# A change to a kernel

A Trainium2 kernel in raw Bass. Each change is traced through the code before it is run; then its result is given, and at the end why.

## The inputs

From the reference program:

~~~python
D_MODEL = 2048
BATCH = 1
SEQ = 256
DEPTH = 1
HEAD_DIM = 128
N_FOX_HEADS = 8
N_MOBA_HEADS = 8
FOX_WIDTH = N_FOX_HEADS * HEAD_DIM
MOBA_WIDTH = N_MOBA_HEADS * HEAD_DIM
MIX_WIDTH = FOX_WIDTH + MOBA_WIDTH
FOX_Q_BLOCK = 128
MOBA_BLOCK = 256
MOBA_TOPK = 3
MOBA_Q_CHUNK = 32
REL_BUCKETS = 32
REL_MAX_DIST = 128
N_GROUPS = 4
EXPERTS_PER_GROUP = 4
N_EXPERTS = N_GROUPS * EXPERTS_PER_GROUP
EXPERT_TOPK = 2
D_EXPERT = 512
EPS = 1e-6
NEG = -1e30
kernel_name = 'hymba_fox_moba_hmoe_layer'
_drawn_inputs = setup_inputs
def setup_inputs(seed: int = 0) -> dict:
    key = jax.random.key(seed)
    ks = jax.random.split(key, 20)
    f32 = jnp.float32
    L = DEPTH
    nrm = jax.random.normal
    x = nrm(ks[0], (BATCH, SEQ, D_MODEL), f32)
    attn_norm_g = 1.0 + 0.02 * nrm(ks[1], (L, D_MODEL), f32)
    w_qkv = nrm(ks[2], (L, D_MODEL, 3 * MIX_WIDTH), f32) * D_MODEL ** -0.5
    w_fg = nrm(ks[3], (L, D_MODEL, N_FOX_HEADS), f32) * (0.1 * D_MODEL ** -0.5)
    w_in = jnp.concatenate([w_qkv, w_fg], axis=-1)
    b_forget = 4.0 + 0.5 * nrm(ks[4], (L, N_FOX_HEADS), f32)
    fox_out_norm_g = 1.0 + 0.02 * nrm(ks[5], (L, FOX_WIDTH), f32)
    moba_out_norm_g = 1.0 + 0.02 * nrm(ks[6], (L, MOBA_WIDTH), f32)
    rel_bias = 0.5 * nrm(ks[7], (N_MOBA_HEADS, REL_BUCKETS), f32)
    w_out = nrm(ks[8], (L, MIX_WIDTH, D_MODEL), f32) * MIX_WIDTH ** -0.5
    ffn_norm_g = 1.0 + 0.02 * nrm(ks[9], (L, D_MODEL), f32)
    w_group_router = nrm(ks[10], (L, D_MODEL, N_GROUPS), f32) * D_MODEL ** -0.5
    b_group_router = 0.01 * nrm(ks[11], (L, N_GROUPS), f32)
    w_expert_router = nrm(ks[12], (L, D_MODEL, N_GROUPS, EXPERTS_PER_GROUP), f32) * D_MODEL ** -0.5
    b_expert_router = 0.01 * nrm(ks[13], (L, N_GROUPS, EXPERTS_PER_GROUP), f32)
    w_gate = nrm(ks[14], (L, N_EXPERTS, D_MODEL, D_EXPERT), f32) * D_MODEL ** -0.5
    w_up = nrm(ks[15], (L, N_EXPERTS, D_MODEL, D_EXPERT), f32) * D_MODEL ** -0.5
    w_down = nrm(ks[16], (L, N_EXPERTS, D_EXPERT, D_MODEL), f32) * D_EXPERT ** -0.5
    final_norm_g = 1.0 + 0.02 * nrm(ks[17], (D_MODEL,), f32)
    return {'x': x, 'attn_norm_g': attn_norm_g, 'w_in': w_in, 'b_forget': b_forget,
            'fox_out_norm_g': fox_out_norm_g, 'moba_out_norm_g': moba_out_norm_g, 'rel_bias': rel_bias,
            'w_out': w_out, 'ffn_norm_g': ffn_norm_g, 'w_group_router': w_group_router,
            'b_group_router': b_group_router, 'w_expert_router': w_expert_router,
            'b_expert_router': b_expert_router, 'w_gate': w_gate, 'w_up': w_up, 'w_down': w_down,
            'final_norm_g': final_norm_g}
def setup_inputs(seed=0):
    import zlib
    import numpy as np
    out = dict(_drawn_inputs(seed))
    spreads = {}
    factors = {'fox_out_norm_g': 11.647,
     'moba_out_norm_g': 11.44,
     'b_group_router': 27.175,
     'b_expert_router': 62.211,
     'final_norm_g': 7.968,
     'ffn_norm_g': 8.0}
    for name, (base, spread) in spreads.items():
        noise = np.random.default_rng([zlib.crc32(name.encode()), seed]).standard_normal(out[name].shape)
        drawn = base * np.exp(spread * noise) if base else spread * noise
        out[name] = jnp.asarray(drawn.astype(out[name].dtype))
    for name, factor in factors.items():
        out[name] = (out[name] * factor).astype(out[name].dtype)
    return out
~~~

## The kernel

This version passes the check below. Parts that the changes do not touch are left out, as marked.

~~~python
from contextlib import ExitStack
import numpy as np
import concourse.bass as bass
from concourse import mybir
ALU = mybir.AluOpType
ACT = mybir.ActivationFunctionType
AX = mybir.AxisListType
F32 = mybir.dt.float32
F32R = mybir.dt.float32r
I32 = mybir.dt.int32
P = 128
T = 256
HALF = T // P
D = 2048
KD = D // P
HD = 128
HEADS = 16
FOX = 8
GROUP_H = 4
HEAD_GROUPS = HEADS // GROUP_H
NE = 16
F = 512
KF = F // P
CAP = 64
PAIRS = NE // 2
# ... lines 26 to 28 left out
NEG = -1e30
BUCKETS = 32
SCALE = HD ** -0.5
# ... lines 32 to 37 stand in the diff
SLOTS_QKV = 3 * KD // KPS
SLOTS_IN = HEAD_GROUPS * SLOTS_QKV
SLOTS_OUT = (D // 512) * KD // KPS
SLOTS_PAIR = 2 * (2 * KD // KPS + KF * D // SLOT)
SLOTS_PASS = PAIRS * SLOTS_PAIR
N_HALVES = 2 * (SLOTS_IN + SLOTS_OUT)
SPLITS = 4
HALF_SLOT = SLOT // 2
assert SLOTS_QKV % RING == 0 and 2 * SLOTS_PAIR % MOE_RING == 0
COLS, C_N = {}, 0
for _name, _n in (("gT", 3 * KD), ("relT", HEADS), ("onehot", 384), ("ident", P), ("tri", P), ("ones", P),
                  ("strict", P), ("window", CAP), ("ramp", 4), ("steps", 4), ("wf", KD * FOX + 24),
                  ("wr", KD * (NG + NE) + 12), ("bf", HALF * FOX), ("rb", HALF * (NG + NE)), ("add4", NG + NE)):
# ... lines 51 to 54 left out
def small_table(i):
# ... lines 56 to 70 left out
    put("gT", gains.reshape(3 * KD, P).T)
    put("wf", i["w_in"][0, :, 3 * D:].reshape(KD, P, FOX).transpose(1, 0, 2))
    routers = np.concatenate([i["w_group_router"][0], i["w_expert_router"][0].reshape(D, NE)], 1)
    put("wr", routers.reshape(KD, P, NG + NE).transpose(1, 0, 2))
# ... lines 75 to 91 left out
def layer(nc, x_in, xT_in, small_in, w_in, w_out, w_gate, w_up, w_down, g_final, out):
    ctx = ExitStack()
    with ctx:
        def sem(name):
            return ctx.enter_context(nc.semaphore(name))
# ... lines 97 to 109 left out
        extra = sb("extra", [P, 4, SLOT])
        gfin = sb("gfin", [P, D])
        sg = sb("sg", [P, F])
        hid = sb("hid", [P, F])
        hidT = sb("hidT", [P, KF, P])
        pickD = sb("pickD", [P, HALF, 2 * CAP])
        pickW = sb("pickW", [P, HALF, 2 * CAP])
        y_sum = sb("y_sum", [P, HALF, D])
        early_a = sb("early_a", [P, 4, SLOT])
# ... lines 119 to 126 left out
        early_b = sb("early_b", [P, 2, SLOT])
        ring = sb("ring", [P, RING, SLOT])
# ... lines 129 to 134 left out
        xeT = heads[:, :].rearrange("p (k s) -> p k s", k=KD)
# ... lines 136 to 138 left out
        y_slots = rows[:, :]
        small = sb("small", [P, C_N])
        def of(name, rows_=P):
# ... lines 142 to 144 left out
        window, ramp, gT = of("window"), of("ramp"), of("gT")
# ... lines 146 to 151 left out
        pickWT = sb("pickWT", [P, T])
# ... lines 153 to 173 left out
        bank = [ctx.enter_context(nc.psum_tensor(f"bank{i}", [P, 512], F32)) for i in range(8)]
        xT_in_s = [sem(f"xT_loaded{c}") for c in range(4)]
        x_loaded, gfin_loaded = sem("x_loaded"), sem("gfin_loaded")
        first_half_in = sem("first_half_in")
        parts_ready = sem("parts_ready")
        parts_moved = sem("parts_moved")
        first_loaded, small_loaded = sem("first_loaded"), sem("small_loaded")
        slot_in = [sem(f"slot_in{s}") for s in range(RING)]
# ... lines 182 to 187 stand in the diff
        band_stored, c_stored, bias_loaded = sem("band_stored"), sem("c_stored"), sem("bias_loaded")
        bias_ready = sem("bias_ready")
        squares = sem("squares")
# ... lines 191 to 205 left out
        routed_pe, pass_ready = sem("routed_pe"), sem("pass_ready")
        y_begun = sem("y_begun")
        pickD_ready, pickW_ready = sem("pickD_ready"), sem("pickW_ready")
# ... lines 209 to 215 stand in the diff
        out_ready, out_stored = sem("out_ready"), sem("out_stored")
        window_ready = sem("window_ready")
        dve_step, act_step = sem("dve_step"), sem("act_step")
# ... lines 219 to 224 left out
        gT_cols = COLS["gT"].start
        OUT_ORDER = [(kind, cb, 2 * kind + j) for kind in range(2) for cb in range(4) for j in range(2)]
        GATHER_BANKS = (6, 7, 4, 5)
        LAST_BANKS = (0, 1, 6, 7)
# ... lines 229 to 240 stand in the diff
            def __init__(self, eng, own):
                self.eng, self.own, self.n = eng, own, 0
            def __call__(self, ins):
# ... lines 244 to 246 left out
        def half_block(n):
            s, part = divmod(n, 2)
            return s, s % RING, slice(part * HALF_SLOT, (part + 1) * HALF_SLOT)
        @block.sync
        def _(sp):
            def qkv_load(hg, s, first):
                b, j = divmod(s, KD // KPS)
                kind, half = divmod(hg, 2) if first else (hg // 2, hg % 2)
                col = kind * 3072 + half * 512 + b * 1024
                if not first or s >= RING:
                    sp.wait_ge(halves_split, 2 * (hg * SLOTS_QKV + s - RING + 1))
                sp.dma_start(ring[:, s % RING, :].rearrange("p (k n) -> p k n", k=KPS),
                             w_in_v[:, j, :, bass.ds(col, 512)]).then_inc(slot_in[s % RING], 16)
            sp.dma_start(small[:, 0:FIRST_COLS], small_in[:, 0:FIRST_COLS]).then_inc(first_loaded, 16)
            def xT_load(c):
                sp.dma_start(xT[:, 4 * c:4 * c + 4, :], xT_in[:, 4 * c:4 * c + 4, :]).then_inc(xT_in_s[c], 16)
            xT_load(0)
            for part, landed in enumerate((first_half_in, slot_in[0])):
                sp.dma_start(ring[:, 0, part * HALF_SLOT:(part + 1) * HALF_SLOT].rearrange("p (k n) -> p k n", k=2),
                             w_in_v[:, 0, 2 * part:2 * part + 2, 0:512]).then_inc(landed, 16)
# ... lines 267 to 271 left out
            sp.dma_start(small[:, FIRST_COLS:], small_in[:, FIRST_COLS:]).then_inc(small_loaded, 16)
            for s in range(3, SLOTS_QKV):
                qkv_load(0, s, True)
                if s == 4:
                    for h in range(HALF):
                        sp.dma_start(x[:, h, :], x_in[0, h * P:(h + 1) * P, :]).then_inc(x_loaded, 16)
# ... lines 278 to 294 stand in the diff
                sp.dma_start(ring[:, n % RING, :].rearrange("p (k n) -> p k n", k=KPS),
                             w_out_v[:, j, :, cb * 512:(cb + 1) * 512]).then_inc(slot_in[n % RING], 16)
# ... lines 297 to 317 stand in the diff
            sp.wait_ge(pass_ready, 1)
            passes = sp.value_load(n_pass[0:1, 0:1], min_val=1, max_val=T // CAP)
            with sp.If(passes > 1):
                with sp.Fori(1, passes) as p:
                    with sp.Fori(0, PAIRS // 2) as body:
                        body_loads(body, p * SLOTS_PASS + body * (2 * SLOTS_PAIR))
            for n in range(4):
                h, cols = n // 2, slice(n % 2 * (D // 2), (n % 2 + 1) * (D // 2))
                sp.wait_ge(out_ready, n + 1)
                sp.dma_start(out[0, h * P:(h + 1) * P, cols], x[:, h, cols]).then_inc(out_stored, 16)
            sp.wait_ge(out_stored, 16 * 4)
        @block.scalar
        def _(act):
            own = Own(act, act_step)
            for s in (exps_ready, gate_read, y_moved_act, t_moved):
                act.sem_inc(s, FREE)
# ... lines 334 to 336 left out
            def high(h, n):
# ... lines 338 to 341 left out
                else:
                    act.wait_ge(slot_in[at], 16 * (SLOTS_QKV // RING * h + s // RING + 1))
                if not (isinstance(h, int) and done < SPLITS):
                    act.wait_ge(halves_used, done - SPLITS + 1)
                nc.scalar.activation(w_hi[:, n % SPLITS, :], ring[:, at, cols], ACT.Copy).then_inc(halves_hi, 1)
            act.wait_ge(first_loaded, 16)
            for k in range(KD):
                if k % 4 == 0:
                    act.wait_ge(xT_in_s[k // 4], 16)
                nc.scalar.activation(hT_hi[:, k, :], xT[:, k, :], ACT.Copy,
                                     scale=gT[:, k:k + 1]).then_inc(hT_hi_ready, 1)
# ... lines 353 to 355 left out
            def attend(h, s):
                g = h - 1
                def turned(a):
                    act.wait_ge(t_full, FREE + 4 * g + a + 1)
                    act.wait_ge(pv_full, FREE + 4 * g + a)
                    nc.scalar.activation(prT[:, :], bank[7][:, 0:3 * P], ACT.Copy).then_inc(t_moved, 1)
                def exps(a):
                    act.wait_ge(nmx_ready, 4 * g + a + 1)
                    act.wait_ge(t_full, FREE + 4 * g + a)
# ... lines 365 to 368 left out
                def outputs(a):
                    n = 4 * g + a
                    act.wait_ge(pv_full, FREE + n + 1)
                    act.wait_ge(sq_added, 1 + n)
                    src = bank[4 + a % 2][:, 0:T]
                    nc.scalar.activation(oT_hi[:, bass.ds(n, 1), :].rearrange("p o t -> p (o t)"), src, ACT.Copy,
                                         scale=small[:, bass.ds(gT_cols + KD + n, 1)])
                    nc.scalar.activation(sq[:, :], src, ACT.Square).then_inc(o_hi_ready, 1)
# ... lines 377 to 382 left out
            def period(h, s, attending):
# ... lines 384 to 387 left out
                if s == SLOTS_QKV - 1:
                    act.wait_ge(halves_used, 2 * SLOTS_QKV * h + 2 * s + 2)
                    if attending:
                        act.wait_ge(pv_full, FREE + 4 * h)
# ... lines 392 to 408 left out
            with act.Fori(1, HEAD_GROUPS) as h:
# ... lines 410 to 418 left out
            def new_xT(cb):
                act.wait_ge(xt_full, 2 * cb + 1)
                nc.scalar.activation(newT[:, 4 * cb:4 * cb + 2, :], tokens_of(bank[XT_BANK[cb]][:, :]),
                                     ACT.Copy).then_inc(xt_moved_act, 1)
            for i in range(SLOTS_OUT):
                if i in (12, 14):
                    new_xT(i // 2 - 6)
                if 2 * i + 4 < 2 * SLOTS_OUT:
# ... lines 427 to 429 left out
                if 2 * i + 5 < 2 * SLOTS_OUT:
# ... lines 431 to 438 left out
            new_x(3)
            new_xT(3)
            root(4)
# ... lines 442 to 470 stand in the diff
                                     accum_out=ssq[:, 12 + n:13 + n]).then_inc(squares, 1)
                if n == 5:
                    root(5, slice(0, 1))
            root(6, slice(1, 2))
        @block.gpsimd
        def _(pool):
# ... lines 477 to 480 left out
            for w, n, gains in ((wf, FOX, gT[:, 0:KD]), (wr, NG + NE, gT[:, 2 * KD:3 * KD])):
                by_block = w[:, 0:KD * n].rearrange("p (k n) -> p k n", k=KD)
                nc.gpsimd.tensor_tensor(by_block, by_block, gains.unsqueeze(2).to_broadcast([P, KD, n]),
                                        ALU.mult).then_inc(wsmall_ready, 1)
# ... lines 485 to 494 left out
            def group_bias(g):
                pool.wait_ge(bias_loaded, 32 * (g + 1))
                if g:
                    pool.wait_ge(s_moved, FREE + 4 * g)
# ... lines 499 to 508 left out
            for n in range(HEADS):
                pool.wait_ge(o_hi_ready, n + 1)
                pool.wait_ge(sq_added, 1 + n)
                dst = sqs[:, n // FOX, :]
# ... lines 513 to 521 stand in the diff
            for s in (s_moved, y_moved_dve, hid_ready, pr_ready, o_moved):
                dve.sem_inc(s, FREE)
            def rsqrt(k, sums, width, row=None, cols=slice(0, 2), beside=None):
                nc.vector.tensor_scalar(ms[:, cols], sums, 1.0 / width, EPS, ALU.mult, ALU.add).then_inc(ms_ready, 1)
                if beside:
                    beside()
                dve.wait_ge(ms_ready, k)
                dve.wait_ge(sd_ready, k + (k > 4))
                guess, error = r0[:, cols], r1[:, cols]
                own(nc.vector.reciprocal(guess, sd[:, cols]))
                own(nc.vector.tensor_tensor(error, guess, guess, ALU.mult))
                own(nc.vector.tensor_tensor(error, error, ms[:, cols], ALU.mult))
                own(nc.vector.tensor_scalar(error, error, -0.5, 1.5, ALU.mult, ALU.add))
                own(nc.vector.tensor_tensor(rs[:, k - 1 if row is None else row, cols], guess, error, ALU.mult))
            def low(h, n):
# ... lines 537 to 539 left out
                ins = nc.vector.tensor_tensor(w_lo[:, n % SPLITS, :], ring[:, at, cols],
                                              w_hi[:, n % SPLITS, :].bitcast(F32), ALU.subtract)
                ins.then_inc(halves_split, 1)
            dve.wait_ge(small_pe, 1)
            nc.vector.tensor_copy(band, bank[7][0:HEADS, 0:384]).then_inc(small_dve, 1)
            for k in range(KD):
                dve.wait_ge(hT_hi_ready, k + 1)
                nc.vector.scalar_tensor_tensor(out=hT_lo[:, k, :], in0=xT[:, k, :], scalar=gT[:, k:k + 1],
                                               in1=hT_hi[:, k, :].bitcast(F32), op0=ALU.mult,
# ... lines 549 to 552 left out
            def attend(h, s, part):
                g = h - 1
                def scores(a):
# ... lines 556 to 558 left out
                    dve.wait_ge(exps_ready, FREE + 4 * g + a)
# ... lines 560 to 564 left out
                    dve.wait_ge(s_moved, FREE + 4 * g + a + 1)
# ... lines 566 to 568 left out
                def probs(a):
                    dve.wait_ge(exps_ready, FREE + 4 * g + a + 1)
                    nc.vector.reciprocal(rinv[:, :], rsum[:, :]).then_inc(pr_ready, 1)
                    dve.wait_ge(pr_ready, FREE + 2 * (4 * g + a) + 1)
# ... lines 573 to 589 left out
            def by_head(h, s, dst, first_bank, scale, moved):
                dve.wait_ge(halves_used, 2 * SLOTS_QKV * h + 2 * s)
                for n in range(2):
                    nc.vector.tensor_tensor(dst[:, 2 * n:2 * n + 2, :], tokens_of(bank[first_bank + n][:, :]),
                                            scale[:, :].unsqueeze(1).to_broadcast([P, 2, T]),
                                            ALU.mult).then_inc(moved, 1)
# ... lines 596 to 649 left out
            def add_out(kind, cb):
                i = OUT_ORDER.index((kind, cb, 2 * kind + 1))
                dve.wait_ge(halves_used, 2 * (SLOTS_IN + i + 1))
# ... lines 653 to 662 left out
            for i in range(SLOTS_OUT):
# ... lines 664 to 675 left out
                if i in (1, 8):
                    dve.wait_ge(sums_full, 1 + i // 8)
                    rsqrt(2 + i // 8, bank[5 if i == 1 else 7][:, 256:258], D // 2)
                    dve.sem_inc(sums_read, 1)
# ... lines 680 to 701 left out
            best1, best2, first = rt[:, :, 40:44], rt[:, :, 44:48], rt[:, :, 48:52]
# ... lines 703 to 709 left out
            dve.wait_ge(parts_ready, 1)
            nc.vector.tensor_copy(hid[:, 0:T], bank[4][:, 0:T]).then_inc(parts_moved, 1)
# ... lines 712 to 722 left out
            for h in range(HALF):
                last = nc.vector.scalar_tensor_tensor(
                    out=rt[:, h, 100:116], in0=rt[:, h, 68:84], scalar=NEG, in1=rt[:, h, 4:20], op0=ALU.mult,
# ... lines 726 to 729 left out
            step(TT(hit, hit, ramp44, ALU.mult))
            step(TR(first, hit, AX.X, ALU.max))
            step(TT(hot2, hit, per_group(first), ALU.is_equal))
            step(TT(hot1, hot1, hot2, ALU.add))
            TT(wide_mask, hot1, per_group(g_hot), ALU.mult).then_inc(small_dve, 1)
# ... lines 735 to 739 left out
            step(TT(exp_e, exp_e, per_group(e_sum), ALU.mult))
            step(TT(exp_e, exp_e, hot1, ALU.mult))
# ... lines 742 to 744 left out
            own(nc.vector.scalar_tensor_tensor(out=pos[:, :, 0:NE], in0=ranks, scalar=1.0, in1=mask[:, :, :],
                                               op0=ALU.add, op1=ALU.mult))
# ... lines 747 to 750 left out
            def pick(dst, pair, ready):
                for half in range(HALF):
                    for e in range(2):
                        n = 2 * pair + e
                        n = slice(n, n + 1) if isinstance(n, int) else bass.ds(n, 1)
                        weight = rs[:, 3, half:half + 1] if dst is pickD else comb[:, half, n]
                        last = nc.vector.tensor_scalar(dst[:, half, e * CAP:(e + 1) * CAP], window, pos[:, half, n],
                                                       weight, ALU.is_equal, ALU.mult)
                last.then_inc(ready, 1)
            pick(pickD, 0, pickD_ready)
            step(TR(e_sum, exp_e, AX.X, ALU.add))
            step(nc.vector.reciprocal(e_sum, e_sum))
            step(TT(e_sum, e_sum, g_hot, ALU.mult))
            step(TT(e_sum, e_sum, per_half(g_sum), ALU.mult))
            step(TT(weight, exp_e, per_group(e_sum), ALU.mult),
                 nc.vector.tensor_scalar(pos[:, :, NE:], pos[:, :, 0:2], -float(CAP), None, ALU.add))
# ... lines 767 to 806 stand in the diff
                dve.wait_ge(squares, HALF + 8 + 4 * (h + 1))
                own(nc.vector.tensor_reduce(ssq[:, 20 + h:21 + h], ssq[:, 12 + 4 * h:16 + 4 * h], AX.X, ALU.add))
            def finish(h, part):
                cols = slice(part * (D // 2), (part + 1) * (D // 2))
                nc.vector.scalar_tensor_tensor(out=x[:, h, cols], in0=y_sum[:, h, cols], scalar=rs[:, 4, h:h + 1],
                                               in1=gfin[:, cols], op0=ALU.mult, op1=ALU.mult).then_inc(out_ready, 1)
# ... lines 813 to 817 left out
            dve.wait_ge(gfin_loaded, 16)
# ... lines 819 to 821 left out
            finish(1, 0)
            finish(1, 1)
        @block.tensor
        def _(pe):
            for s in (pv_full, wt_full, t_full):
                pe.sem_inc(s, FREE)
            def split_product(dst, lhs, rhs, k, cols, rhs_of, first, last):
                hi, lo = lhs[0][:, k, cols], lhs[1][:, k, cols]
                nc.tensor.matmul(dst, hi, rhs_of(rhs[0]), start=first, stop=False)
                nc.tensor.matmul(dst, hi, rhs_of(rhs[1]), start=False, stop=False)
                return nc.tensor.matmul(dst, lo, rhs_of(rhs[0]), start=False, stop=last)
            def half_product(h, n, lhs, dst, k0, k_first, k_last):
                pe.wait_ge(halves_split, 2 * SLOTS_QKV * h + n + 1)
                for half in range(HALF):
                    for kk in range(2):
                        last = split_product(bank[dst + half][:, :], lhs, (w_hi, w_lo), k0 + kk,
# ... lines 838 to 840 left out
                last.then_inc(halves_used, 1)
            def narrow_product(dst, tokens, w, n, ks, first, last):
                for k in ks:
                    quad = slice(k % 4 * QUAD, (k % 4 + 1) * QUAD)
                    ins = nc.tensor.matmul(dst[quad, 0:T], w[:, k * n:k * n + QUAD], tokens[:, k, :],
                                           start=k < first + 4, stop=k > last - 4)
                return ins
            def add_quarters(dst, parts, n):
                for half in range(HALF):
                    ins = nc.tensor.matmul(dst[:, half * QUAD:half * QUAD + n], parts[:, half * P:(half + 1) * P],
# ... lines 851 to 855 left out
            def attend(h, s):
                g = h - 1
                def scores(a):
# ... lines 859 to 861 left out
                    pe.wait_ge(s_moved, FREE + 4 * g + a)
                    for qt in range(HALF):
                        dst = bank[6][:, 0:P] if qt == 0 else bank[6][:, P:3 * P]
                        n = (qt + 1) * P
                        last = nc.tensor.matmul(dst, qT[:, a, qt * P:n], kT[:, a, 0:n], start=True, stop=True)
                    last.then_inc(s_full, 1)
                def values(a):
                    pe.wait_ge(t_moved, FREE + 4 * g + a + 1)
                    pe.wait_ge(v_moved, 2 * h)
                    if a >= 2:
                        pe.wait_ge(o_moved, FREE + 4 * g + a - 1)
                    dst, v = bank[4 + a % 2], v_tok[:, :, a * HD:(a + 1) * HD]
# ... lines 874 to 876 left out
                def turn(a):
                    pe.wait_ge(pr_ready, FREE + 2 * (4 * g + a) + 2)
                    pe.wait_ge(t_moved, FREE + 4 * g + a)
# ... lines 880 to 888 left out
            def turned_product(h, n, dst, k0):
                pe.wait_ge(halves_split, 2 * SLOTS_QKV * h + n + 1)
                for kk in range(2):
                    k = k0 + kk
                    for a in range(GROUP_H):
                        to = bank[dst + a // 2][:, a % 2 * T:(a % 2 + 1) * T]
# ... lines 895 to 900 left out
                last.then_inc(halves_used, 1)
            def period(h, s, attending):
                b, j = divmod(s, KD // KPS)
                if attending and j == 0:
                    pe.wait_ge((q_moved, k_moved, v_moved)[b], 2 * h)
                    if b == 2:
                        pe.wait_ge(o_moved, FREE + 4 * h)
# ... lines 908 to 916 left out
            for s in range(SLOTS_QKV):
# ... lines 918 to 920 left out
                if s == 3:
                    pe.wait_ge(small_loaded, 16)
                    pe.wait_ge(wsmall_ready, 1)
                    narrow_product(bank[6], xT, wf, FOX, range(KD), 0, KD - 1).then_inc(small_pe, 1)
# ... lines 925 to 962 left out
            for i, (kind, cb, j) in enumerate(OUT_ORDER):
                dst = OUT_BANKS[kind, cb]
                if j == 2 * kind:
# ... lines 966 to 968 left out
                    elif (kind, cb) in ((0, 2), (0, 3)):
                        pe.wait_ge(fox_added, 2 * cb - 2)
                    elif (kind, cb) in ((1, 2), (1, 3)):
                        pe.wait_ge(fox_added, 2 * cb + 2)
                    if (kind, cb) == (1, 0):
                        pe.wait_ge(o_moved, FREE + HEADS)
                    if (kind, cb) == (1, 1):
                        pe.wait_ge(sums_read, 2)
                for part in range(2):
                    half_product(HEAD_GROUPS, 2 * i + part, (oT_hi, oT_lo), dst, KPS * j + 2 * part, 8 * kind,
# ... lines 979 to 996 left out
            route(3).then_inc(parts_ready, 1)
            pe.wait_ge(parts_moved, 1)
            add_quarters(bank[5], hid, NG + NE).then_inc(routed_pe, 1)
            pe.wait_ge(small_dve, 7)
            masks = mask[:, :, :].rearrange("p h e -> p (h e)")
            nc.tensor.matmul(bank[1][:, 0:2 * NE], strict, masks, start=True, stop=False, skip_group_check=True)
            nc.tensor.matmul(bank[1][:, NE:3 * NE], ones, masks, start=False, stop=False, skip_group_check=True)
            nc.tensor.matmul(bank[1][:, 2 * NE:3 * NE], ones, mask[:, 0, :], start=False, stop=True,
# ... lines 1005 to 1016 stand in the diff
                    if c == 2:
                        pe.wait_ge(y_moved_dve, FREE + 2 * q)
                    for k in range(4):
                        for half in range(HALF):
                            kd = 4 * c + k
                            last = nc.tensor.matmul(bank[GATHER_BANKS[c]][:, k * P:(k + 1) * P],
                                                    x[:, half, kd * P:(kd + 1) * P], pickD[:, half, :],
                                                    start=(half == 0), stop=(half == HALF - 1))
                    last.then_inc(g_full, 1)
                gather(0)
                for m in range(2):
                    for j in range(KD // KPS):
                        if m == 0 and j < 3:
                            gather(j + 1)
                        if m == 0:
                            pe.wait_ge(g_moved, 4 * q + j + 1)
                        if j == 0:
                            pe.wait_ge((gate_read, hid_ready)[m], FREE + q)
                        at = 2 * (m * (KD // KPS) + j)
                        s = [landed(at + e) for e in range(2)]
                        for k in range(KPS):
                            kd = KPS * j + k
                            for e in range(2):
                                last = nc.tensor.matmul(bank[m][e * CAP:(e + 1) * CAP, :],
                                                        xeT[:, kd, e * CAP:(e + 1) * CAP],
                                                        s[e][:, k * 512:(k + 1) * 512],
# ... lines 1043 to 1058 stand in the diff
                        last.then_inc(wt_full, 1)
                pe.wait_ge(hid_ready, FREE + q + 1)
                for k in range(KF):
                    last = nc.tensor.transpose(bank[6][:, k * P:(k + 1) * P], hid[:, k * P:(k + 1) * P], ident)
                last.then_inc(hidT_full, 1)
                pe.wait_ge(hidT_moved, q + 1)
                pe.wait_ge(wt_moved, q + 1)
                for k in range(KF):
                    s = [landed(2 * (2 * KD // KPS + k) + e) for e in range(2)]
                    for cb in range(4):
                        for e in range(2):
                            last = nc.tensor.matmul(bank[2 + cb][e * CAP:(e + 1) * CAP, :],
                                                    hidT[:, k, e * CAP:(e + 1) * CAP],
                                                    s[e][:, cb * 512:(cb + 1) * 512],
# ... lines 1073 to 1089 stand in the diff
    import concourse.bacc as bacc
    from concourse.bass_utils import run_bass_kernel_spmd
    nc = bacc.Bacc("TRN2", target_bir_lowering=False, num_devices=1)
    i = {n: np.asarray(a) for n, a in inputs.items()}
    arrays = {
        "x": i["x"],
        "xT": i["x"][0].T.reshape(KD, P, T).transpose(1, 0, 2),
        "small": small_table(i),
        "w_in": i["w_in"], "w_out": i["w_out"], "w_gate": i["w_gate"], "w_up": i["w_up"], "w_down": i["w_down"],
        "g_final": i["final_norm_g"],
# ... lines 1100 to 1107 left out
~~~

## The check

Each version is built for the chip and then run in the instruction-level simulator with its race detector on. The run must end, and the outputs must be finite and agree with the reference within bounds. A version can fail by a data race, a semaphore race, a deadlock, NaN or inf, wrong values, a read of memory that it has not written, or a refusal by the build. The simulator fills memory that was never written with NaN and refuses most reads of bytes that still belong to an earlier tile. The race detector takes semaphore waits and drains, with what follows from them, as order. Queue order serves between TensorE's matmuls and transposes, except in the row-tile case below; on another engine it does not order a compute instruction's write after an earlier compute instruction's read, whatever the distance. It also counts as data races, when nothing orders them, two engines on one PSUM bank and 32-partition quadrant, reads included; two matmuls from different row tiles of one tiling mode into one bank and quadrant; and two Pool instructions in which different Q7 cores both read or both write the same 16 partitions, the cores being counted from each operand's start partition. A wait on an engine's compute instruction covers its earlier compute instructions. Most reads of SBUF or PSUM bytes last written under another tensor's name are refused, padding included.

## Change 1, to the kernel above

~~~diff
--- before.py
+++ after.py
@@ -32,6 +32,7 @@
 SLOT = 2048
 RING = 6
 MOE_RING = 16
+ONCE = 4
 EARLY = 6
 KPS = SLOT // 512
 FREE = 1
@@ -182,6 +183,7 @@
         halves_hi, halves_split = sem("halves_hi"), sem("halves_split")
         halves_used = sem("halves_used")
         moe_in = [sem(f"moe_in{s}") for s in range(MOE_RING)]
+        once_in = [sem(f"once_in{s}") for s in range(ONCE)]
         moe_used = sem("moe_used")
         hT_hi_ready, hT_ready = sem("hT_hi_ready"), sem("hT_ready")
         wsmall_ready = sem("wsmall_ready")
@@ -209,7 +211,6 @@
         g_full, g_moved = sem("g_full"), sem("g_moved")
         hidT_full, hidT_moved = sem("hidT_full"), sem("hidT_moved")
         scat_full, scat_moved = sem("scat_full"), sem("scat_moved")
-        y_zero = sem("y_zero")
         wt_full, wt_moved = sem("wt_full"), sem("wt_moved")
         gate_read, hid_ready = sem("gate_read"), sem("hid_ready")
         y_moved_act, y_moved_dve = sem("y_moved_act"), sem("y_moved_dve")
@@ -229,12 +230,18 @@
         LAST_ORDER = (0, 2, 1, 3)
         XT_BANK = {0: 4, 1: 6, 2: 6, 3: 0}
         OUT_BANKS = {(0, 0): 0, (0, 1): 2, (0, 2): 0, (0, 3): 2, (1, 0): 4, (1, 1): 6, (1, 2): 0, (1, 3): 2}
-        def moe_slot(j):
-            s = j % MOE_RING
+        def moe_slot(j, first=False):
+            if first and MOE_RING <= j < MOE_RING + ONCE:
+                s = j - MOE_RING
+                return (y_sum[:, 0, :], y_sum[:, 1, :], gfin[:, :], y_slots)[s], once_in[s], 0
+            turn, s = divmod(j if first and j < MOE_RING else j - ONCE, MOE_RING)
             if s < EARLY:
-                return early_a[:, s, :] if s < 4 else early_b[:, s - 4, :]
-            s -= EARLY
-            return ring[:, (SLOTS_IN + SLOTS_OUT + s) % RING, :] if s < RING else extra[:, s - RING, :]
+                to = early_a[:, s, :] if s < 4 else early_b[:, s - 4, :]
+            elif s < EARLY + RING:
+                to = ring[:, (SLOTS_IN + SLOTS_OUT + s - EARLY) % RING, :]
+            else:
+                to = extra[:, s - EARLY - RING, :]
+            return to, moe_in[s], turn
         def tokens_of(cols):
             return cols.rearrange("p (k t) -> p k t", k=2)
         class Own:
@@ -278,17 +285,17 @@
             with sp.Fori(1, HEAD_GROUPS) as hg:
                 for s in range(SLOTS_QKV):
                     qkv_load(hg, s, False)
-            def moe_load(j, pair, j_in_pair):
+            def moe_load(j, pair, j_in_pair, first=False):
                 c, e = divmod(j_in_pair, 2)
                 n = KD // KPS
                 w, c = ((w_gate_v, c), (w_up_v, c - n), (w_down_v, c - 2 * n))[min(c // n, 2)]
                 src = w[:, bass.ds(2 * pair + e, 1), c]
-                dst = moe_slot(j)
+                dst, landed, _ = moe_slot(j, first)
                 if w is w_down_v:
                     src = src.rearrange("p o d -> p (o d)")
                 else:
                     dst, src = dst.rearrange("p (k f) -> p k f", k=KPS), src.rearrange("p o k f -> p (o k) f")
-                sp.dma_start(dst, src).then_inc(moe_in[j % MOE_RING], 16)
+                sp.dma_start(dst, src).then_inc(landed, 16)
             for i, (_, cb, j) in enumerate(OUT_ORDER):
                 n = SLOTS_IN + i
                 sp.wait_ge(halves_split, 2 * (n - RING + 1))
@@ -297,21 +304,25 @@
                 if i == 7:
                     sp.wait_ge(halves_used, 2 * SLOTS_IN)
                 if i in (7, 9):
-                    moe_load(i - 7, 0, i - 7)
-                    moe_load(i - 6, 0, i - 6)
+                    moe_load(i - 7, 0, i - 7, True)
+                    moe_load(i - 6, 0, i - 6, True)
                 if i == 12:
                     sp.wait_ge(pv_full, FREE + HEADS)
-                    moe_load(4, 0, 4)
-                    moe_load(5, 0, 5)
+                    moe_load(4, 0, 4, True)
+                    moe_load(5, 0, 5, True)
             def body_loads(body, base, first=False):
                 for j in range(EARLY if first else 0, 2 * SLOTS_PAIR):
-                    if not first or j >= MOE_RING:
+                    if first and j < EARLY + RING:
+                        sp.wait_ge(halves_split, 2 * (SLOTS_IN + SLOTS_OUT - RING + 1 + j - EARLY))
+                    elif first and j < MOE_RING + ONCE:
+                        sp.wait_ge(halves_used, N_HALVES)
+                        if j == MOE_RING + ONCE - 1:
+                            sp.wait_ge(parts_ready, 1)
+                    elif first and j < 2 * MOE_RING + ONCE:
+                        sp.wait_ge(moe_used, j - ONCE - MOE_RING + 1)
+                    else:
                         sp.wait_ge(moe_used, base + (j - MOE_RING + 1))
-                    elif j < EARLY + RING:
-                        sp.wait_ge(halves_split, 2 * (SLOTS_IN + SLOTS_OUT - RING + 1 + j - EARLY))
-                    else:
-                        sp.wait_ge(halves_used, N_HALVES)
-                    moe_load(j, 2 * body + j // SLOTS_PAIR, j % SLOTS_PAIR)
+                    moe_load(j, 2 * body + j // SLOTS_PAIR, j % SLOTS_PAIR, first)
             body_loads(0, 0, True)
             with sp.Fori(1, PAIRS // 2) as body:
                 body_loads(body, body * (2 * SLOTS_PAIR))
@@ -442,29 +453,31 @@
             act.wait_ge(small_dve, 8)
             nc.scalar.activation(less[:, :, :], less[:, :, :], ACT.Exp).then_inc(small_act, 1)
             act.wait_ge(pass_ready, 1)
-            act.dma_start(gfin[:, :], g_final.partition_broadcast(P)).then_inc(gfin_loaded, 16)
-            for h in range(HALF):
-                nc.scalar.activation(y_sum[:, h, :], x[:, h, :], ACT.Copy).then_inc(y_begun, 1)
             passes = act.value_load(n_pass[0:1, 0:1], min_val=1, max_val=T // CAP)
-            with act.Fori(0, passes) as p:
-                with act.Fori(0, PAIRS) as i:
-                    q = p * PAIRS + i
-                    base = q * SLOTS_PAIR
-                    act.wait_ge(moe_used, base + 8)
-                    act.wait_ge(hid_ready, FREE + q)
-                    nc.scalar.activation(sg[:, :], bank[0][:, :], ACT.Silu).then_inc(gate_read, 1)
-                    act.wait_ge(hidT_full, q + 1)
-                    nc.scalar.activation(hidT[:, :, :].rearrange("p k s -> p (k s)"), bank[6][:, :],
-                                         ACT.Copy).then_inc(hidT_moved, 1)
-                    act.wait_ge(moe_used, base + SLOTS_PAIR)
-                    for cb in range(2):
-                        nc.scalar.activation(y_slots[:, cb * 512:(cb + 1) * 512], bank[2 + cb][:, :],
-                                             ACT.Copy).then_inc(y_moved_act, 1)
+            def pair(q, first=False):
+                base = q * SLOTS_PAIR
+                act.wait_ge(moe_used, base + 8)
+                act.wait_ge(hid_ready, FREE + q)
+                nc.scalar.activation(sg[:, :], bank[0][:, :], ACT.Silu).then_inc(gate_read, 1)
+                act.wait_ge(hidT_full, q + 1)
+                nc.scalar.activation(hidT[:, :, :].rearrange("p k s -> p (k s)"), bank[6][:, :],
+                                     ACT.Copy).then_inc(hidT_moved, 1)
+                if first:
+                    act.dma_start(gfin[:, :], g_final.partition_broadcast(P)).then_inc(gfin_loaded, 16)
+                    for h in range(HALF):
+                        nc.scalar.activation(y_sum[:, h, :], x[:, h, :], ACT.Copy).then_inc(y_begun, 1)
+                act.wait_ge(moe_used, base + SLOTS_PAIR)
+                for cb in range(2):
+                    nc.scalar.activation(y_slots[:, cb * 512:(cb + 1) * 512], bank[2 + cb][:, :],
+                                         ACT.Copy).then_inc(y_moved_act, 1)
+            pair(0, True)
+            with act.Fori(1, passes * PAIRS) as q:
+                pair(q)
             nc.scalar.activation(sd[:, :], ms[:, :], ACT.Sqrt).then_inc(sd_ready, 1)
             for n in range(8):
                 h, cb = divmod(n, 4)
                 cb = LAST_ORDER[cb]
-                act.wait_ge(scat_moved, passes * (8 * PAIRS) + n + 1)
+                act.wait_ge(scat_moved, passes * (8 * PAIRS) + n - 7)
                 if n >= 2:
                     act.wait_ge(squares, HALF + 8 + n - 1)
                 nc.scalar.activation((sg, hid)[n % 2][:, :], y_sum[:, h, cb * 512:(cb + 1) * 512], ACT.Square,
@@ -513,9 +526,6 @@
                 nc.gpsimd.tensor_tensor(dst, dst, sq[:, :], ALU.add).then_inc(sq_added, 1)
                 if n % GROUP_H == GROUP_H - 1 and n < HEADS - 1:
                     group_bias(n // GROUP_H + 1)
-            nc.gpsimd.memset(pickWT[:, :], 0.0)
-            pool.wait_ge(parts_ready, 1)
-            nc.gpsimd.memset(y_slots, 0.0).then_inc(y_zero, 1)
         @block.vector
         def _(dve):
             own = Own(dve, dve_step)
@@ -767,40 +777,49 @@
             step(nc.vector.tensor_copy(comb[:, :, NE:], comb[:, :, 0:2]))
             dve.wait_ge(pass_ready, 1)
             passes = dve.value_load(n_pass[0:1, 0:1], min_val=1, max_val=T // CAP)
-            with dve.Fori(0, passes) as p:
-                with dve.Fori(0, PAIRS) as i:
-                    q = p * PAIRS + i
-                    base = q * SLOTS_PAIR
-                    for c in range(4):
-                        dve.wait_ge(g_full, 4 * q + c + 1)
-                        nc.vector.tensor_tensor(
-                            xeT[:, 4 * c:4 * c + 4, :],
-                            bank[GATHER_BANKS[c]][:, :].rearrange("p (k s) -> p k s", k=4),
-                            gT[:, 2 * KD + 4 * c:2 * KD + 4 * c + 4].unsqueeze(2).to_broadcast([P, 4, P]),
-                            ALU.mult).then_inc(g_moved, 1)
-                    dve.wait_ge(wt_full, FREE + q)
-                    pick(pickW, i, pickW_ready)
+            def pair(q, i, first=False):
+                base = q * SLOTS_PAIR
+                for c in range(4):
+                    dve.wait_ge(g_full, 4 * q + c + 1)
+                    nc.vector.tensor_tensor(
+                        xeT[:, 4 * c:4 * c + 4, :],
+                        bank[GATHER_BANKS[c]][:, :].rearrange("p (k s) -> p k s", k=4),
+                        gT[:, 2 * KD + 4 * c:2 * KD + 4 * c + 4].unsqueeze(2).to_broadcast([P, 4, P]),
+                        ALU.mult).then_inc(g_moved, 1)
+                dve.wait_ge(wt_full, FREE + q)
+                pick(pickW, i, pickW_ready)
+                if not first:
                     dve.wait_ge(y_begun, HALF)
                     for n in range(8):
                         cb, h = divmod(n, HALF)
-                        dve.wait_ge(scat_full, 8 * q + n + 1)
+                        dve.wait_ge(scat_full, 8 * q + n - 7)
                         part = y_sum[:, h, cb * 512:(cb + 1) * 512]
                         nc.vector.tensor_tensor(part, part, bank[7 - n % 2][:, :], ALU.add).then_inc(scat_moved, 1)
-                    dve.wait_ge(wt_full, FREE + q + 1)
-                    nc.vector.tensor_copy(pickWT[:, :], bank[2][:, 0:T]).then_inc(wt_moved, 1)
-                    dve.wait_ge(gate_read, FREE + q + 1)
-                    dve.wait_ge(moe_used, base + 16)
-                    nc.vector.tensor_tensor(hid[:, :], sg[:, :], bank[1][:, :], ALU.mult).then_inc(hid_ready, 1)
-                    pick(pickD, i + 1, pickD_ready)
-                    dve.wait_ge(moe_used, base + SLOTS_PAIR)
-                    for cb in range(2, 4):
-                        nc.vector.tensor_copy(y_slots[:, cb * 512:(cb + 1) * 512],
-                                              bank[2 + cb][:, :]).then_inc(y_moved_dve, 1)
+                dve.wait_ge(wt_full, FREE + q + 1)
+                nc.vector.tensor_copy(pickWT[:, :], bank[2][:, 0:T]).then_inc(wt_moved, 1)
+                dve.wait_ge(gate_read, FREE + q + 1)
+                dve.wait_ge(moe_used, base + 16)
+                nc.vector.tensor_tensor(hid[:, :], sg[:, :], bank[1][:, :], ALU.mult).then_inc(hid_ready, 1)
+                pick(pickD, i + 1, pickD_ready)
+                dve.wait_ge(moe_used, base + SLOTS_PAIR)
+                for cb in range(2, 4):
+                    nc.vector.tensor_copy(y_slots[:, cb * 512:(cb + 1) * 512],
+                                          bank[2 + cb][:, :]).then_inc(y_moved_dve, 1)
+            def next_window(p):
                 nc.vector.tensor_scalar(window, window, float(CAP), None, ALU.add).then_inc(window_ready, 1)
                 dve.wait_ge(window_ready, p + 1)
+            pair(0, 0, True)
+            with dve.Fori(1, PAIRS) as i:
+                pair(i, i)
+            next_window(0)
+            with dve.If(passes > 1):
+                with dve.Fori(1, passes) as p:
+                    with dve.Fori(0, PAIRS) as i:
+                        pair(p * PAIRS + i, i)
+                    next_window(p)
             def add_last(n):
                 h, cb = n // 4, LAST_ORDER[n % 4]
-                dve.wait_ge(scat_full, passes * (8 * PAIRS) + n + 1)
+                dve.wait_ge(scat_full, passes * (8 * PAIRS) + n - 7)
                 part = y_sum[:, h, cb * 512:(cb + 1) * 512]
                 nc.vector.tensor_tensor(part, part, bank[LAST_BANKS[n % 4]][:, :], ALU.add).then_inc(scat_moved, 1)
             def total(h):
@@ -1005,12 +1024,12 @@
                              skip_group_check=True).then_inc(routed_pe, 1)
             pe.wait_ge(pass_ready, 1)
             passes = pe.value_load(n_pass[0:1, 0:1], min_val=1, max_val=T // CAP)
-            def pair(body, u):
+            def pair(body, u, first=False):
                 q = body * 2 + u
                 def landed(j):
-                    j += u * SLOTS_PAIR
-                    pe.wait_ge(moe_in[j % MOE_RING], 16 * (j // MOE_RING + 1) + body * (16 * 2 * SLOTS_PAIR // MOE_RING))
-                    return moe_slot(j)
+                    to, loaded, turn = moe_slot(u * SLOTS_PAIR + j, first)
+                    pe.wait_ge(loaded, 16 * (turn + 1) + body * (16 * 2 * SLOTS_PAIR // MOE_RING))
+                    return to
                 def gather(c):
                     if c == 0:
                         pe.wait_ge(pickD_ready, q + 1)
@@ -1043,16 +1062,16 @@
                                                         start=(kd == 0), stop=(kd == KD - 1))
                                 if k == KPS - 1:
                                     last.then_inc(moe_used, 1)
-                    if m == 0:
-                        pe.wait_ge(y_zero, 1)
+                    if m == 0 and not (first and u == 0):
                         pe.wait_ge(y_moved_act, FREE + 2 * q)
                         for n in range(8):
                             cb, half = divmod(n, HALF)
                             if n >= 2:
-                                pe.wait_ge(scat_moved, 8 * q + n - 1)
+                                pe.wait_ge(scat_moved, 8 * q + n - 9)
                             nc.tensor.matmul(bank[7 - n % 2][:, :], pickWT[:, half * P:(half + 1) * P],
                                              y_slots[:, cb * 512:(cb + 1) * 512], start=True,
                                              stop=True).then_inc(scat_full, 1)
+                    if m == 0:
                         pe.wait_ge(pickW_ready, q + 1)
                         for half in range(HALF):
                             last = nc.tensor.transpose(bank[2][:, half * P:(half + 1) * P], pickW[:, half, :], ident)
@@ -1073,17 +1092,18 @@
                                                     start=(k == 0), stop=(k == KF - 1))
                             if cb == 3:
                                 last.then_inc(moe_used, 1)
-            with pe.Fori(0, passes) as p:
-                with pe.Fori(0, PAIRS // 2) as body:
-                    for u in range(2):
-                        pair(p * (PAIRS // 2) + body, u)
+            for u in range(2):
+                pair(0, u, True)
+            with pe.Fori(1, passes * (PAIRS // 2)) as body:
+                for u in range(2):
+                    pair(body, u)
             pairs = passes * PAIRS
             for n in range(8):
                 half, cb = n // 4, LAST_ORDER[n % 4]
                 if n < 4:
                     pe.wait_ge((y_moved_act, y_moved_dve)[cb // 2], FREE + 2 * pairs - 1 + cb % 2)
                 else:
-                    pe.wait_ge(scat_moved, 8 * pairs + n - 3)
+                    pe.wait_ge(scat_moved, 8 * pairs + n - 11)
                 nc.tensor.matmul(bank[LAST_BANKS[n % 4]][:, :], pickWT[:, half * P:(half + 1) * P],
                                  y_slots[:, cb * 512:(cb + 1) * 512], start=True, stop=True).then_inc(scat_full, 1)
 def kernel(**inputs):
~~~

### Trace

1. The diff, hunk by hunk.
 - `ONCE = 4` and four semaphores `once_in` are added; `y_zero` is dropped.
 - `moe_slot(j, first)` now returns buffer, semaphore and turn. First-body tiles 16..19 go to `y_sum[:, 0]`, `y_sum[:, 1]`, `gfin` and `y_slots`; later tiles shift by 4.
 - `moe_load` and `body_loads` use the returned semaphore and new waits.
 - ACT: the pair loop is peeled. The `gfin` DMA and the `y_sum` copies move into the first pair; the tail counts on `scat_moved` drop by 8.
 - Pool: the memsets of `pickWT` and `y_slots` go.
 - DVE: the first pair skips the scatter adds; `scat_full` counts drop by 8.
 - PE: `landed` uses the turn; the first pair's scatter (banks 6 and 7) is skipped; the body loop is flattened.

2. Sizes. KPS = 2048/512 = 4 and KD = 16, so SLOTS_QKV = 12, SLOTS_IN = 48, SLOTS_OUT = 16, SLOTS_PAIR = 2·(8+4) = 24. A body is 48 tiles. In a pair, tiles 0..7 are gate, 8..15 up, 16..23 down.

3. Do the slot turns agree between loader and reader?
 - First body: j = 0..15 fill slots 0..15, turn 0. j = 20 gives divmod(16, 16) = (1, 0); j = 35 gives (1, 15); j = 36 gives (2, 0); j = 47 gives (2, 11). Slots 0..11 receive three loads, 12..15 two.
 - Body 1: j = 0 gives divmod(-4, 16) = (-1, 12), and the wait is 16·0 + 48 = 48, the third load of slot 12. j = 4 gives (0, 0) and 64, the fourth load of slot 0.
 - Each later body adds 48 per slot, so the counts agree.

4. Do the refill waits protect the earlier tile in the ring?
 - j = 20 waits `moe_used` 1 and replaces tile 0. j = 35 waits 16 and replaces tile 15.
 - j = 36 takes the last branch, 0 + 21, replacing tile 20.
 - Body 1, j = 0 waits 48 - 15 = 33, replacing tile 32.
 - PE increments `moe_used` in tile order, one for each e at `k == KPS - 1` and one at `cb == 3`. These refills are covered.

5. Do the shifted scatter counts balance? DVE at q = 1, n = 0 waits `scat_full` 8+0-7 = 1, and PE at q = 1, n = 2 waits `scat_moved` 8+2-9 = 1. With one pass, eight pairs give 56 scatters before the tail. The tail at n = 0 waits 64-7 = 57, and PE at n = 4 waits 64+4-11 = 57, the first tail add. They balance.

6. Does removing the memsets expose an unwritten read? PE's first scatter is at q = 1. `pickWT` was written by DVE at q = 0, and PE passed `pe.wait_ge(wt_moved, q + 1)` in that pair. The `y_slots` columns are written by ACT and DVE at the end of pair 0. The q = 1 scatter waits `y_moved_act` at FREE + 2; the DVE part is covered through `pickD_ready`-style waits only in lines before it, and the `hid_ready` wait of FREE + q does not cover copies issued afterwards. What does cover them is `gather` at c = 2: `pe.wait_ge(y_moved_dve, FREE + 2 * q)`, run at m = 0, j = 1, before the scatter. This closes.

7. Tile 19 in `y_slots`: the load waits for `parts_ready`, the same point at which the removed memset could write. PE reads it in the down product of pair 0, at k = 1. ACT and DVE write `y_slots` only after `moe_used` reaches 0 + 24, which counts all the tiles of the pair. That overwrite is ordered after the reads. The earlier users of `rows` are in lines left out.

8. Do `y_sum` and `gfin` get the same protection? They hold tiles 16, 17 and 18, the weights PE reads in the down product as `s[e][:, cb * 512:(cb + 1) * 512]`. ACT's order in `pair(0, True)` is:
 - `act.wait_ge(moe_used, base + 8)`, that is 8;
 - `act.wait_ge(hid_ready, FREE + q)`, that is 1, already met by FREE;
 - Silu; `act.wait_ge(hidT_full, q + 1)`, that is 1; the `hidT` copy, which raises `hidT_moved`;
 - `act.dma_start(gfin[:, :], ...)` and the two copies `y_sum[:, h, :] <- x[:, h, :]`;
 - only then `act.wait_ge(moe_used, base + SLOTS_PAIR)`, that is 24.

9. What is the strongest fact ACT holds at the overwrite? `hidT_full` 1 follows the PE transposes, which wait for `hid_ready` FREE + 1, whose DVE product waits for `moe_used` 16. So tiles 0..15 are consumed. Tiles 16..18 are not: PE reaches them after `pe.wait_ge(hidT_moved, q + 1)`, which ACT itself raises just before overwriting. The reads therefore come after the release, with no increment from them back to ACT before its writes.

10. Can another semaphore order it? PE's down product waits `hidT_moved` 1, `wt_moved` 1 and `once_in`, none of which is raised by the `y_sum` copies or the `gfin` DMA. `y_begun` is waited on by DVE only from pair 1, and `gfin_loaded` by DVE near the end. ACT waits on no `once_in` either, so the copies are also unordered against SP's load DMAs into the same bytes. Nor does a shared issuing path help: the Trainium skill's DMA page says that the ordering available between DMAs is the completion semaphore. So `gfin` has two unordered DMA writers besides PE's read of it.

11. Does the overlap really occur? ACT goes from the `hidT` copy directly into the DMA and the `y_sum` copies, while PE begins with `y_sum[:, 0]` and `y_sum[:, 1]` at k = 0 and reads `gfin` at k = 1. Both sides are released by the same event, so the conflict exists on every schedule for a detector that takes semaphores as order. The data would also be damaged: expert weights replaced by x or the gain, or the base of `y_sum` replaced by weights.

12. Is there an earlier hang or refusal? SP's wait for `moe_used` 1 at j = 20 needs only tile 0 and the earlier loads; `parts_ready` precedes the MoE loop. `passes * PAIRS` as a loop bound follows arithmetic already used on `passes` in waits. No cycle or illegal operand appears in the printed lines.

13. Weighing: slot turns, refills and scatter counts hold. The certain fault is in ACT's first pair, where `y_sum` and `gfin` are overwritten before the `moe_used` wait of 24, while PE reads them as tiles 16..18. Wrong values would be a consequence, but the unordered accesses come first. The forecast is a data race in SBUF on `y_sum` or `gfin`.

Verdict before the run: it fails with a data race (chance of passing: 3 in 100).

### Result

The version failed with a data race.

~~~text
RaceCondition: Single-core race (core 0)
WRITE(gfin) without proper synchronization with prior op WRITE(gfin) that updates once_in2 to 16, but this WRITE only waited on once_in2 >= 0. Both are SDMA packets (numbered per (queue, engine) ring, over the whole run, in the order their producers registered them): prior is packets on HWDGE queue of SP (qSPDynamicHW) engines 0,1,2,3,4,5,6,7,8,9,10,11,12,13,14,15 (#91 on engine 0); current is packets on HWDGE queue of Activation (qActDynamicHW) engines 0,1,2,3,4,5,6,7,8,9,10,11,12,13,14,15 (#0 on engine 0): different DMA queues, and nothing but a waited semaphore orders packets across queues. [cut]
Prior Instruction I-279 :  SP DMACopy wait:S[halves_used]>=128 out=[dt.float32@gfin_set:[[2048, 128], [1, 2048]]] in=[dt.float32@in_w_down_set+262144:[[2048, 128], [1, 2048]]] queue=qSPDynamicHW mode=Copy oob_is_err=True cce_op=AluOpType.bypass single_packet=False ant_dge_precooked=True  update:S[once_in2]+=16
Current Instruction I-1483 : ACT DMACopy out=[dt.float32@gfin_set:[[2048, 128], [1, 2048]]] in=[dt.float32@in_g_final_set:[[0, 128], [1, 2048]]] queue=qActDynamicHW mode=Copy oob_is_err=True cce_op=AluOpType.bypass single_packet=False ant_dge_precooked=True  update:S[gfin_loaded]+=16
~~~

## Why change 1 failed

Another version passed the same check. Against the failing version (the hunks that bear on the fault; 8 others are left out):

~~~diff
--- before.py
+++ after.py
@@ -462,14 +463,14 @@
                 act.wait_ge(hidT_full, q + 1)
                 nc.scalar.activation(hidT[:, :, :].rearrange("p k s -> p (k s)"), bank[6][:, :],
                                      ACT.Copy).then_inc(hidT_moved, 1)
+                act.wait_ge(moe_used, base + SLOTS_PAIR)
+                for cb in range(2):
+                    nc.scalar.activation(y_slots[:, cb * 512:(cb + 1) * 512], bank[2 + cb][:, :],
+                                         ACT.Copy).then_inc(y_moved_act, 1)
                 if first:
                     act.dma_start(gfin[:, :], g_final.partition_broadcast(P)).then_inc(gfin_loaded, 16)
                     for h in range(HALF):
                         nc.scalar.activation(y_sum[:, h, :], x[:, h, :], ACT.Copy).then_inc(y_begun, 1)
-                act.wait_ge(moe_used, base + SLOTS_PAIR)
-                for cb in range(2):
-                    nc.scalar.activation(y_slots[:, cb * 512:(cb + 1) * 512], bank[2 + cb][:, :],
-                                         ACT.Copy).then_inc(y_moved_act, 1)
             pair(0, True)
             with act.Fori(1, passes * PAIRS) as q:
                 pair(q)
~~~

The rule, from the message and from the Trainium skill's DMA page: nothing but a waited completion semaphore orders DMAs on the different queues of SP and ACT.

`moe_slot` puts first-body tile 18 in `gfin[:, :]`, landing on `once_in[2]`. SP loads it (I-279) after `sp.wait_ge(halves_used, N_HALVES)`, which is 2·(48 + 16) = 128. In `pair(0, True)` ACT refills the same bytes by `act.dma_start(gfin[:, :], ...)` (I-1483) before its wait for `moe_used` 24. Its latest wait, `hidT_full` 1, goes back through `hid_ready` to `moe_used` 16. That covers tiles 0 to 15, so ACT has `once_in2 >= 0` only.

In the kernel before the change the same DMA was safe because no weight tile lay in `gfin`.

The repair moves `act.wait_ge(moe_used, base + SLOTS_PAIR)` and the `y_slots` copies above the DMA and the `y_sum` copies. At 24, PE has waited for every `once_in` and read all the tiles. This is a cure: both the load and the matmul reads come before the overwrite.

A chip could be harmed too. PE's down product waits for the `hidT` copy, and ACT's overwrite follows that copy in its program with no further wait, so gains or x can replace weights still to be read. That outcome was not run on a chip.

The trace in hindsight. The forecast was right. Steps 8 to 10 decided it: ACT's strongest fact is `moe_used` 16, and step 10 names the very pair reported, SP's load against ACT's DMA into `gfin`. Step 11 puts PE's reads first; the message reports the two writes. Its "released by the same event" is too simple, since PE also waits for `wt_moved` and the loads, as step 10 lists; the race does not depend on it.

Step 6 is false in "covered through `pickD_ready`-style waits": `pick(pickD, i + 1, pickD_ready)` is issued before DVE's `y_slots` copies, so it does not cover them. `y_moved_dve` at FREE + 2 = 3 does, as the same step goes on to say.

The second fault, the `y_sum` copies over tiles 16 and 17, is absent from the passing version, where they too follow `moe_used` 24. Step 7 left earlier users of `rows` to unprinted lines; the pass raised no complaint there.

To carry over. When idle buffers are lent to one-time weight tiles, check that each buffer's first regular write, DMA or copy, waits on a count that includes the last read of the lent tile, not merely on an earlier stage of the same pair.
